# A change to a kernel

A Trainium2 kernel in Tile. Each change is traced through the code before it is run; then its result is given, and at the end why.

## The reference

~~~python
import math
import jax
import jax.numpy as jnp
from jax import lax
import numpy as np
D_MODEL = 1024
BATCH = 1
SEQ = 2048
DEPTH = 1
HEAD_DIM = 64
A_Q_HEADS = 8
A_KV_HEADS = 2
A_WINDOW = 128
B_GROUPS = ((128, 1), (512, 4), (2048, 16))
B_HEADS_PER_GROUP = 8
A_WIDTH = A_Q_HEADS * HEAD_DIM
B_WIDTH = B_HEADS_PER_GROUP * HEAD_DIM
N_BRANCHES = 2
N_BUCKETS = 32
MAX_DISTANCE = 1024
REL_HEADS = A_Q_HEADS + len(B_GROUPS) * B_HEADS_PER_GROUP
PROJ_SIZES = (A_WIDTH, A_KV_HEADS * HEAD_DIM, A_KV_HEADS * HEAD_DIM,
              len(B_GROUPS) * B_WIDTH, len(B_GROUPS) * B_WIDTH, len(B_GROUPS) * B_WIDTH,
              A_WIDTH, B_WIDTH, N_BRANCHES * D_MODEL)
IN_WIDTH = sum(PROJ_SIZES)
EPS = 1e-6
NEG_INF = -1e30
kernel_name = "hybrid_gated_window_dilated_attention_block"
def rms_norm(x, gain):
    xf = x.astype(jnp.float32)
    y = xf * lax.rsqrt(jnp.mean(xf * xf, axis=-1, keepdims=True) + EPS)
    return (y * gain.astype(jnp.float32)).astype(x.dtype)
def t5_bucket(rel):
    half = N_BUCKETS // 2
    max_exact = half // 2
    ret = (rel > 0).astype(jnp.int32) * half
    n = jnp.abs(rel)
    nf = jnp.maximum(n, max_exact).astype(jnp.float32)
    large = max_exact + (jnp.log(nf / max_exact) / math.log(MAX_DISTANCE / max_exact)
                         * (half - max_exact)).astype(jnp.int32)
    large = jnp.minimum(large, half - 1)
    return ret + jnp.where(n < max_exact, n, large)
def banded_attention(q, k, v, half_window, stride, bias_table, sink):
    bsz, L, H, dh = q.shape
    KV = k.shape[2]
    G = H // KV
    blk = half_window
    nb = -(-L // blk)
    Lp = nb * blk
    pad = Lp - L
    qb = jnp.pad(q, ((0, 0), (0, pad), (0, 0), (0, 0))).reshape(bsz, nb, blk, KV, G, dh)
    def windows(t):
        tp = jnp.pad(t, ((0, 0), (blk, blk + pad), (0, 0), (0, 0))).reshape(bsz, nb + 2, blk, KV, dh)
        return jnp.concatenate([tp[:, :-2], tp[:, 1:-1], tp[:, 2:]], axis=2)
    kw = windows(k)
    vw = windows(v)
    scores = jnp.einsum('bnqkgd,bnmkd->bkgnqm', qb, kw).astype(jnp.float32)
    qi = jnp.arange(blk)
    mi = jnp.arange(3 * blk)
    rel = mi[None, :] - blk - qi[:, None]
    bias = bias_table[t5_bucket(rel * stride)]
    bias = bias.transpose(2, 0, 1).reshape(KV, G, 1, blk, 3 * blk).astype(jnp.float32)
    blocks = jnp.arange(nb)[:, None, None] * blk
    qpos = blocks + qi[None, :, None]
    kpos = blocks - blk + mi[None, None, :]
    valid = (kpos >= 0) & (kpos < L) & (jnp.abs(kpos - qpos) <= half_window)
    logits = jnp.where(valid, scores + bias, NEG_INF)
    lse = jax.nn.logsumexp(logits, axis=-1)
    if sink is not None:
        lse = jnp.logaddexp(lse, sink.astype(jnp.float32).reshape(KV, G, 1, 1))
    probs = jnp.exp(logits - lse[..., None])
    out = jnp.einsum('bkgnqm,bnmkd->bnqkgd', probs.astype(v.dtype), vw)
    out = out.reshape(bsz, Lp, H, dh)[:, :L]
    lse = lse.transpose(0, 3, 4, 1, 2).reshape(bsz, Lp, H)[:, :L]
    return out, lse
def dilated_group(q, k, v, window, dilation, bias_table):
    bsz, S, H, dh = q.shape
    L = S // dilation
    def to_sub(t):
        return t.reshape(bsz, L, dilation, H, dh).transpose(0, 2, 1, 3, 4).reshape(bsz * dilation, L, H, dh)
    out, lse = banded_attention(to_sub(q), to_sub(k), to_sub(v), window // (2 * dilation),
                                dilation, bias_table, None)
    out = out.reshape(bsz, dilation, L, H, dh).transpose(0, 2, 1, 3, 4).reshape(bsz, S, H, dh)
    lse = lse.reshape(bsz, dilation, L, H).transpose(0, 2, 1, 3).reshape(bsz, S, H)
    return out, lse
def head_rms_norm(t, gain):
    return rms_norm(t, gain)
def setup_inputs(seed: int = 0) -> dict:
    key = jax.random.key(seed)
    ks = jax.random.split(key, 16)
    f32 = jnp.float32
    x = jax.random.normal(ks[0], (BATCH, SEQ, D_MODEL), f32)
    norm_gain = 1.0 + 0.02 * jax.random.normal(ks[1], (DEPTH, D_MODEL), f32)
    w_in = jax.random.normal(ks[2], (DEPTH, D_MODEL, IN_WIDTH), f32) * D_MODEL ** -0.5
    q_norm_a = 1.0 + 0.02 * jax.random.normal(ks[3], (DEPTH, HEAD_DIM), f32)
    k_norm_a = 1.0 + 0.02 * jax.random.normal(ks[4], (DEPTH, HEAD_DIM), f32)
    q_norm_b = 1.0 + 0.02 * jax.random.normal(ks[5], (DEPTH, HEAD_DIM), f32)
    k_norm_b = 1.0 + 0.02 * jax.random.normal(ks[6], (DEPTH, HEAD_DIM), f32)
    sink_a = 0.5 * jax.random.normal(ks[7], (DEPTH, A_Q_HEADS), f32)
    rel_bias = 0.5 * jax.random.normal(ks[8], (N_BUCKETS, REL_HEADS), f32)
    w_branch_a = jax.random.normal(ks[9], (DEPTH, A_WIDTH, D_MODEL), f32) * A_WIDTH ** -0.5
    w_branch_b = jax.random.normal(ks[10], (DEPTH, B_WIDTH, D_MODEL), f32) * B_WIDTH ** -0.5
    b_merge = 0.1 * jax.random.normal(ks[11], (DEPTH, N_BRANCHES, D_MODEL), f32)
    w_out = jax.random.normal(ks[12], (DEPTH, D_MODEL, D_MODEL), f32) * D_MODEL ** -0.5
    return {"x": x, "norm_gain": norm_gain, "w_in": w_in, "q_norm_a": q_norm_a,
            "k_norm_a": k_norm_a, "q_norm_b": q_norm_b, "k_norm_b": k_norm_b,
            "sink_a": sink_a, "rel_bias": rel_bias, "w_branch_a": w_branch_a,
            "w_branch_b": w_branch_b, "b_merge": b_merge, "w_out": w_out}
def reference(x, norm_gain, w_in, q_norm_a, k_norm_a, q_norm_b, k_norm_b, sink_a,
              rel_bias, w_branch_a, w_branch_b, b_merge, w_out):
    bsz, S, D = x.shape
    n_groups = len(B_GROUPS)
    scale = HEAD_DIM ** -0.5
    split_idx = [int(i) for i in np.cumsum(PROJ_SIZES)[:-1]]
    for layer in range(DEPTH):
        h = rms_norm(x, norm_gain[layer])
        proj = h @ w_in[layer]
        qa, ka, va, qb, kb, vb, ga, gb, mg = jnp.split(proj, split_idx, axis=-1)
        qa = head_rms_norm(qa.reshape(bsz, S, A_Q_HEADS, HEAD_DIM), q_norm_a[layer]) * scale
        ka = head_rms_norm(ka.reshape(bsz, S, A_KV_HEADS, HEAD_DIM), k_norm_a[layer])
        va = va.reshape(bsz, S, A_KV_HEADS, HEAD_DIM)
        ya, _ = banded_attention(qa, ka, va, A_WINDOW, 1, rel_bias[:, :A_Q_HEADS], sink_a[layer])
        ya = ya.reshape(bsz, S, A_WIDTH) * jax.nn.silu(ga)
        qb = head_rms_norm(qb.reshape(bsz, S, n_groups, B_HEADS_PER_GROUP, HEAD_DIM), q_norm_b[layer]) * scale
        kb = head_rms_norm(kb.reshape(bsz, S, n_groups, B_HEADS_PER_GROUP, HEAD_DIM), k_norm_b[layer])
        vb = vb.reshape(bsz, S, n_groups, B_HEADS_PER_GROUP, HEAD_DIM)
        outs = []
        lses = []
        for g, (window, dilation) in enumerate(B_GROUPS):
            c0 = A_Q_HEADS + g * B_HEADS_PER_GROUP
            o, l = dilated_group(qb[:, :, g], kb[:, :, g], vb[:, :, g], window, dilation,
                                 rel_bias[:, c0:c0 + B_HEADS_PER_GROUP])
            outs.append(o)
            lses.append(l)
        alpha = jax.nn.softmax(jnp.stack(lses, axis=0), axis=0)
        yb = jnp.sum(alpha[..., None].astype(x.dtype) * jnp.stack(outs, axis=0), axis=0)
        yb = yb.reshape(bsz, S, B_WIDTH) * jax.nn.silu(gb)
        br_a = ya @ w_branch_a[layer]
        br_b = yb @ w_branch_b[layer]
        gates = jax.nn.sigmoid(mg.reshape(bsz, S, N_BRANCHES, D).astype(jnp.float32)
                               + b_merge[layer].astype(jnp.float32)).astype(x.dtype)
        merged = gates[:, :, 0] * br_a + gates[:, :, 1] * br_b
        x = x + merged @ w_out[layer]
    return x
_drawn_inputs = setup_inputs
def setup_inputs(seed=0):
    import zlib
    import numpy as np
    out = dict(_drawn_inputs(seed))
    spreads = {}
    factors = {'norm_gain': 8.0,
     'q_norm_a': 8.0,
     'k_norm_a': 8.0,
     'q_norm_b': 8.0,
     'k_norm_b': 8.0,
     'sink_a': 8.0,
     'rel_bias': 3.027,
     'b_merge': 8.0}
    for name, (base, spread) in spreads.items():
        noise = np.random.default_rng([zlib.crc32(name.encode()), seed]).standard_normal(out[name].shape)
        drawn = base * np.exp(spread * noise) if base else spread * noise
        out[name] = jnp.asarray(drawn.astype(out[name].dtype))
    for name, factor in factors.items():
        out[name] = (out[name] * factor).astype(out[name].dtype)
    return out
~~~

## The kernel

This version passes the check below. Parts that the changes do not touch are left out, as marked.

~~~python
from contextlib import ExitStack
import heapq
import numpy as np
import concourse.bass as bass
import concourse.tile as tile
from concourse import mybir
from concourse.masks import make_identity
# ... lines 8 to 13 stand in the diff
PSUM = bass.MemoryType.PSUM
DRAM = bass.MemoryType.DRAM
S = 2048
D = 1024
NT = S // 128
NCH = D // 128
HD = 64
EPS = 1e-6
DIL = (1, 4, 16)
QKE = 2.0 ** -22
PSC = 2.0 ** 14
VSC = 2.0 ** -20
SX = 2.0 ** 10
SE = S + 256
DCS = (3, 1, 5, 0, 4, 2)
BCS = (0, 4, 1, 5, 2, 6, 3, 7)
def unit_order():
    us = [("A", 0, 0)]
    for p in range(4):
        us.append(("B", p, 1))
        if p == 0:
            us.append(("A", 1, 0))
        us.append(("B", p, 2))
        us.append(("B", p, 0))
    return us
UNITS = unit_order()
NU = len(UNITS)
NPAIR = 8 * NU
EVAC = (0.015, 0.025, 0.099)
NORM = (0.028, 0.136, 0.32, 0.626, 0.744, 0.904, 0.962, 1.033, 1.118)
LS = 2.887
LAGS = {'A': (-0.21, 0.002, 0.019, 0.144, 0.276, 0.337, 0.417), 'B': (-0.156, -0.001, 0.042, 0.169, 0.19, 0.379, 0.525)}
LV = {'A': 1.111, 'B': 1.829}
OUT = 0.007
B_LAST = 0.763
# ... lines 49 to 55 stand in the diff
G_PREP = (5.907, 6.882, 7.102, 7.671, 7.712, 7.812, 7.942)
N_PREP = (6.3, 7.15, 7.753)
B_GAP = (0.25, 0.138, 0.231)
Y_FREE = 0.15
Y_MAX = (0.026, 0.815, 0.839)
X_SQ = (5.098, 1.401, 9.779, 2.051)
X_CH = (9.3, 2.65, 1.024, 0.955, 1.155, 1.305)
X_ST = (1.3, 0.179)
X_G = (7.5, 15.282, 45.87)
X_GP = (2.1, 5.694, 7.094, 7.694, 8.894, 10.194)
X_W = (14.0, 38.0, 48.0, 1.1, 4.8, 5.2, 6.3, 0.6, 50.255)
X_WARM = (24, 16, 16, 16, 12)
X_TH = (0.8, 2.173, 3.5)
T_Y = (2.0, 0.8, 1.6, 1.5, 4.0, 26.0, 0.5, 1.3, 2.1, 1.6, 2.0)
T_P = ((0, 0.0, 0.03), (1, 3.0, 50.0), (2, 56.0, 75.0), (3, 82.0, 102.0), (4, 108.5, 128.3))
T_O = ((0, 62.0, 84.0), (1, 136.4, 154.0), (2, 136.9, 164.6), (3, 183.9, 190.0))
T_G = (143.4, 174.8, 176.0, 177.4)
T_S = (2.0, 11.0, 0.85, 1.6, 0.75, 1.5, 0.9, 1.3, 0.8)
T_H = (157.4, 2.0, 0.02)
T_GATE = (0.1, 0.1, 0.9, 1.0, 1.0)
T_W = (0.3, 5.5, 1.1, 8.5, 0.9, 14.0, 14.7, 16.2, 0.9, 0.8)
T_B = (20.0, 6.5, 1.55, 0.8)
T_BR = (7.0, 0.95, 20.0, 9.0, 34.0)
T_A = (0.3, 0.2, 1.5, 0.8, 1.2)
T_M = (16.0, 14.0, 2.0, 2.0, 1.0)
T_OUT = (0.1, 0.1, 1.431, 2.0)
FILLS = ((2, None, (2, 2, 4, 5)), (3, 0, (8, 9, 10, 12)), (4, 1, (17, 18, 20, 21)), (5, 2, (24, 25, 26, 28)), (6, 3, (32, 35, 37, 38)), (7, 4, (40, 41, 42, 44)), (9, 6, (57, 59, 60, 61)), (10, 7, (64, 65, 66, 68)), (11, 10, (88, 89, 90, 92)), (8, 13, (116, 116, 118, 118)))
XT_BUFS = 14
RING = 576
KQ_COPY = 0.45
V_SLOTS = 14
PT_BUFS = 4
N_BIAS_A = 384
N_BIAS_B = 256
def block_kernel(tc, x, w_units, w_gate, w_mrg, w_brn, w_out, w_bra, gain, qkg, sink, bias_a, bias_b, b_merge, out):
    nc = tc.nc
    V = nc.vector
    A = nc.scalar
    G = nc.gpsimd
    T = nc.tensor
    es = ExitStack()
    cst = es.enter_context(tc.tile_pool(name="cst", bufs=1))
    xs = ExitStack()
    xp = xs.enter_context(tc.tile_pool(name="xp", bufs=1, side="right"))
    wp = es.enter_context(tc.tile_pool(name="wp", bufs=2))
    us = es.enter_context(tc.tile_pool(name="us", bufs=1))
    main = ExitStack()
    sm = main.enter_context(tc.tile_pool(name="sm", bufs=4))
    ubuf = us.tile([128, 192], F32, name="ubuf")
    ucount = [0]
    def ucol():
        ucount[0] += 1
        return ubuf[:, ucount[0] - 1:ucount[0]]
    dr = es.enter_context(tc.tile_pool(name="dr", bufs=1, space=DRAM))
    done = set()
    idf = cst.tile([128, 128], F32, name="idf")
    make_identity(nc, idf[:])
    ones = cst.tile([128, 128], F32, name="ones")
    V.memset(ones[:], 1.0)
    XH = xp.tile([128, NCH, SE], F16, name="XH")
    XL = xp.tile([128, NCH, SE], F16, name="XL")
    gn = cst.tile([128, NCH], F32, name="gn")
    def pow2(mx, name):
        m = sm.tile([128, 1], F32, name="pw_m")
        V.tensor_scalar(m[:], mx, 2.0 ** -14, None, OP.max)
        p = sm.tile([128, 1], F32, name="pw_p")
        V.tensor_scalar(p[:].bitcast(I32), m[:].bitcast(I32), 0x7F800000, None, OP.bitwise_and)
        r = sm.tile([128, 1], F32, name="pw_r")
        V.reciprocal(r[:], p[:])
        s = ucol()
        inv = ucol()
        V.tensor_scalar(s[:], r[:], 2.0 ** 14, None, OP.mult)
        V.tensor_scalar(inv[:], p[:], 2.0 ** -14, None, OP.mult)
        return s, inv
    wtiles = {}
    def raw_tile():
        return wp.tile([128, NCH, 384], F32, name="wraw", bufs=1)
    def w_load(u, parts=(0, 1, 2, 3)):
        if u not in wtiles:
            wtiles[u] = [raw_tile()]
# ... lines 136 to 144 left out
    held = [False, True]
    def norm_sum(sq, n=4):
        if held[0]:
            return None
        held[0] = held[1]
        ps = norm_bank[0]()
        T.matmul(ps[:, 0:n], lhsT=ones[:], rhs=sq, start=True, stop=True)
        return ps[:, 0:n]
    def norm_pow(ps):
        held[0] = False
# ... lines 155 to 165 left out
    def w_square(u, i):
        raw = wtiles[u][0]
        if i == 0:
            wtiles[u] += [wp.tile([128, NCH, 384], F16, name="wh"), wp.tile([128, NCH, 384], F16, name="wl"),
# ... lines 170 to 174 left out
        ps = norm_sum(wtiles[u][3][:])
# ... lines 176 to 179 left out
        raw, wh, wl, ps = wtiles[u]
        s, inv = norm_pow(ps)
        wtiles[u] = [raw, s, inv, wh, wl]
    def w_hi(u, i):
# ... lines 184 to 186 left out
        A.activation(wh[:, c, :n], raw[:, c, :n], AF.Copy, scale=s[:])
# ... lines 188 to 238 left out
    s_p = main.enter_context(tc.tile_pool(name="sp", bufs=3, space=PSUM))
    pt_p = main.enter_context(tc.tile_pool(name="pt", bufs=1, space=PSUM))
    norm_bank = [lambda: pt_p.tile([128, 512], F32, name="pt")]
# ... lines 242 to 244 left out
    def tproj(ps, wh, wl, c0, q, nch=NCH, XHt=XH, XLt=XL, ch0=0):
        for f in tproj_list(ps, wh, wl, c0, q, nch, XHt, XLt, ch0):
            f()
    def tproj_list(ps, wh, wl, c0, q, nch=NCH, XHt=XH, XLt=XL, ch0=0):
# ... lines 249 to 251 left out
        for ch in range(ch0, ch0 + nch):
            for w, xx in ((wh, XHt), (wh, XLt), (wl, XHt)):
                i = len(out)
                out.append(lambda w=w, xx=xx, ch=ch, i=i: T.matmul(
                    ps[:], lhsT=w[:, ch, c0:c0 + 128], rhs=xx[:, ch, ts], start=(i == 0), stop=(i == n - 1)))
        return out
    gw = {}
    def g_load(c, raw=None, parts=(0, 1)):
# ... lines 260 to 263 left out
        gw[c] = [raw]
    def g_gain(c, i):
        v = gw[c][0][:, 4 * i:4 * i + 4, :]
        G.tensor_tensor(v, v, gn[:, 4 * i:4 * i + 4].unsqueeze(2).to_broadcast([128, 4, 128]), OP.mult)
    def g_square(c):
        pool = gp if c > 1 else sp0
        bufs = 1 if c > 1 else 2
        gh = pool.tile([128, NCH, 128], F16, name="gh", bufs=bufs)
        gl = pool.tile([128, NCH, 128], F16, name="gl", bufs=bufs)
        sq = sm.tile([128, 1], F32, name="gsq")
        A.activation(gh[:], gw[c][0], AF.Square, accum_out=sq[:])
        gw[c] += [gh, gl, sq]
    def g_sum(c):
        ps = norm_sum(gw[c][3][:], 1)
        if ps is None:
            return False
        gw[c][3] = ps
    def g_pow(c):
        raw, gh, gl, ps = gw[c]
# ... lines 283 to 285 left out
        gw[c] = (gh, gl, ih, raw, s)
    def g_hi(c):
        gh, gl, ih, raw, s = gw[c]
        A.activation(gh[:], raw, AF.Copy, scale=s[:])
    def g_lo(c):
        gh, gl, ih, raw, s = gw[c]
        V.scalar_tensor_tensor(gl[:], raw, s[:], gh[:], OP.mult, OP.subtract)
        done.add(("g", c))
    def g_step(c, q):
        assert ("g", c) in done
        gh, gl, ih = gw[c][:3]
        m = None if c < 8 else 4 + c
        ps = pj_p.tile([128, 512], F32, name="pj")
        return tproj_list(ps, gh, gl, 0, q), gate_steps(ps, c, q, ih, m)
    def gate_steps(ps, c, q, ih, m):
# ... lines 301 to 308 left out
        def gate():
            if m is None:
                V.scalar_tensor_tensor(th[0][:], th[0][:], 1.0, ps[:], OP.add, OP.mult)
        def store():
# ... lines 313 to 315 left out
        return tanh, gate, store
    heap, seq = [], [0]
    def at(t, f, *args):
        seq[0] += 1
        heapq.heappush(heap, (t, seq[0], f, args))
    now = [0.0]
    def until(t):
        while heap and heap[0][0] <= t:
            now[0], _, f, args = heapq.heappop(heap)
            f(*args)
    def chain(steps):
        steps = sorted(steps, key=lambda e: e[0])
        done = [0]
        def go(k):
            if done[0] < k or steps[k][1](*steps[k][2:]) is False:
                at(now[0] + .04, go, k)
            else:
                done[0] = k + 1
        for k, e in enumerate(steps):
# ... lines 335 to 356 left out
    def x_square(t):
# ... lines 358 to 360 left out
        jk = sp0.tile([128, D], F16, name="jk")
# ... lines 362 to 373 left out
    def x_turn(t, h):
        xps[t, h] = ps = s_p.tile([128, 4, 128], F32, name="s")
        for c in range(4):
            cc = 4 * h + c
            T.transpose(ps[:, c, :], xts[t][:, 128 * cc:128 * cc + 128], idf[:])
    def x_hi(t, h):
        A.activation(XH[:, 4 * h:4 * h + 4, 128 * t:128 * t + 128], xps[t, h][:], AF.Copy)
# ... lines 381 to 400 left out
    def warm(n):
        ps = pv_p.tile([128, 512], F32, name="pv")
        v = ones[:].bitcast(F16)
        for _ in range(n):
            T.matmul(ps[:, 0:256], lhsT=v[:, 0:128], rhs=v, start=True, stop=True)
# ... lines 406 to 435 left out
    for c in range(3):
# ... lines 437 to 439 left out
        chain([(b + X_GP[0] * i, g_gain, c, i) for i in range(2)]
              + [(b + d, f, c) for d, f in zip(X_GP[1:], (g_square, g_sum, g_pow, g_hi, g_lo))])
    at(X_W[0], w_load, 0)
    steps = [(X_W[2] + X_W[4], w_sum, 0), (X_W[2] + X_W[5], w_pow, 0)]
    for i in range(4):
        steps += [(X_W[1] + 1.9 * i, w_gain, 0, i), (X_W[2] + X_W[3] * i, w_square, 0, i),
                  (X_W[2] + X_W[6] + X_W[3] * i, w_hi, 0, i), (X_W[2] + X_W[6] + X_W[7] + X_W[3] * i, w_lo, 0, i)]
    chain(steps)
# ... lines 448 to 468 left out
    wk = main.enter_context(tc.tile_pool(name="wk", bufs=2, reuse_waits="tile"))
# ... lines 470 to 525 left out
    ring = wk.tile([128, 6, 2 * RING], F16, name="kq", bufs=1)
    blocks = [0]
    vring = wk.tile([128, V_SLOTS, 2, 130], F16, name="vt", bufs=1)
    vfree = list(range(V_SLOTS))
    G.memset(vring[:, :, :, HD:HD + 1], 2.0 ** -14)
    class Pair:
# ... lines 532 to 535 left out
        def matmuls(self, i):
# ... lines 537 to 540 left out
            for ch in range(NCH):
                for lhs, rhs in ((h, un.wh), (h, un.wl), (lo, un.wh)):
                    k = len(out)
                    out.append(lambda lhs=lhs, rhs=rhs, ch=ch, k=k: T.matmul(
                        ps[:, :384], lhsT=lhs[:, ch, :], rhs=rhs[:, ch, :], start=(k == 0), stop=(k == 23)))
            return out
        def plan(self, e):
            for i in range(2):
                for d, f in zip(EVAC, (self.evac_qk, self.v_hi, self.v_lo)):
                    at(e[i] + d, f, i)
            steps = (self.square, self.stats, self.newton, self.scale, self.gain, self.hi, self.lo, self.swap, self.turn)
            for d, f in zip(NORM, steps):
                at(e[1] + d, f)
        def evac_qk(self, i):
            if i == 0:
                self.rw = wk.tile([128, 640], F32, name="rw")
            n = self.nh * HD
            A.activation(self.rw[:, n * i:n * i + n], self.ps[i][:, :n], AF.Copy)
        def v_hi(self, i):
# ... lines 560 to 565 left out
            A.activation(vt[:, :nv, 0:HD], psv, AF.Copy, scale=VSC)
# ... lines 567 to 572 left out
        def square(self):
            n = 2 * self.nh * HD
            self.sp = wk.tile([128, 2, 6, 2, HD], F16, name="spl")
            self.sq = self.sp[:].rearrange("p a b c d -> p (a b c d)").bitcast(F32)
# ... lines 577 to 596 left out
        def hi(self):
            n = 2 * self.nh
            self.q = self.rw[:, :n * HD].rearrange("p (s h e) -> p s h e", s=2, e=HD)
            A.activation(self.sp[:, :, :self.nh, 0, :], self.q, AF.Copy)
        def lo(self):
            sp, nh = self.sp, self.nh
            V.tensor_tensor(sp[:, :, :nh, 1, :], self.q, sp[:, :, :nh, 0, :], OP.subtract)
        def swap(self):
            sp, nh, nq = self.sp, self.nh, self.un.nq
            for i in range(2):
                G.tensor_copy(sp[:, i, nh:, :, :], sp[:, i, nq:nh, ::-1, :])
        def turn(self):
            un = self.un
            for i, (r, c) in enumerate(self.subsets):
# ... lines 611 to 613 left out
                nc.sync.dma_start_transpose(out=ring[:, :, o:o + 128], in_=self.sp[:, i].rearrange("p a b c -> p (a b c)"))
                un.kq[r, c] = ring, o
                if un.shift and c % 4 == 0:
                    at(now[0] + KQ_COPY, self.edge, r, c, o)
        def edge(self, r, c, o):
            un = self.un
            if c:
                e = RING * (o < RING) + 512
                A.activation(ring[:, :un.nq, e:e + 64], ring[:, :un.nq, o:o + 64], AF.Copy)
            elif un.n == 4:
                A.activation(ring[:, :, o + 512:o + 576], ring[:, :, o:o + 64], AF.Copy)
                un.kq[r, 4] = ring, o + 512
            else:
                first = wk.tile([128, 6, 64], F16, name="kq0", bufs=1)
                A.activation(first[:], ring[:, :, o:o + 64], AF.Copy)
                un.kq[r, un.n] = first, 0
            if c and c + 4 == un.n:
                A.activation(ring[:, :un.nq, o + 512:o + 576], un.kq[r, un.n][0][:, :un.nq, :], AF.Copy)
    class Item:
# ... lines 633 to 651 left out
        def plan(self, s):
            un = self.un
            steps = (self.room, self.logits, self.maxima, self.exps, self.hi, self.lo, self.turn)
            for d, f in zip(LAGS[un.kind], steps):
# ... lines 656 to 661 left out
        def room(self):
            un, W, w = self.un, self.W, self.width
            pr = wk.tile([128, 768], F32, name="pr")
# ... lines 665 to 669 left out
        def logits(self):
# ... lines 671 to 685 left out
            for j in range(2):
# ... lines 687 to 689 left out
                for kt, k0, k1 in runs:
                    for v in range(2):
                        T.matmul(self.sv[j][:, o:o + k1 - k0], lhsT=q[:, h, qo:qo + 128],
                                 rhs=kt[:, un.nq + kh + v * un.nk, k0:k1], start=(v == 0), stop=(v == 1))
                    o += k1 - k0
        def stat(self, j):
            un = self.un
            if un.kind == "A" or un.g == 0:
                return un.nm[:, self.i, self.h0 + j:self.h0 + j + 1]
            return self.z[:, j, 65:66]
        def maxima(self):
            un, W = self.un, self.W
            if not (un.kind == "A" or un.g == 0):
                self.z = wk.tile([128, 2, 66], F32, name="z", bufs=6)
            for j in range(2):
                V.tensor_tensor_reduce(out=self.pv[:, j, self.p0:self.p0 + W], in0=self.sv[j],
                                       in1=un.bias[:, self.h0 + j, self.b0:self.b0 + W],
                                       scale=ISIG[un.br][:], scalar=3.0e38, op0=OP.add, op1=OP.min,
                                       accum_out=self.stat(j))
        def exps(self):
            for j in range(2):
                v = self.pv[:, j, self.p0:self.p0 + self.W]
                A.activation(v, v, AF.Exp, bias=self.stat(j), scale=-1.0)
        def hi(self):
            n = 2 * len(self.segs)
            self.sp = wk.tile([128, 1536], F16, name="p2", bufs=3)[:, :256 * n]
            A.activation(self.sp[:, :128 * n], self.pr, AF.Copy, scale=PSC)
        def lo(self):
            n = 2 * len(self.segs)
            V.scalar_tensor_tensor(self.sp[:, 128 * n:], self.pr, PSC, self.sp[:, :128 * n], OP.mult, OP.subtract)
        def turn(self):
            n = 2 * len(self.segs)
            pt = wk.tile([128, 1536], F16, name="pt16", bufs=PT_BUFS)[:, :256 * n]
            pt = pt.rearrange("p (a b) -> p a b", b=128)
            nc.sync.dma_start_transpose(out=pt, in_=self.sp)
            self.ph, self.pl = pt[:, :n, :], pt[:, n:, :]
        def values(self):
            un, n = self.un, len(self.segs)
            self.po = pv_p.tile([128, 2, 72], F32, name="pv")
            for j in range(2):
                vh = 0 if un.kind == "A" else j
                for k, (p, c0, w) in enumerate(((self.ph, 0, HD + 1), (self.ph, 66, HD), (self.pl, 0, HD + 1))):
                    for s, key in enumerate(self.segs):
                        T.matmul(self.po[:, j, :w], lhsT=p[:, n * j + s, :], rhs=un.v[key][:, vh, c0:c0 + w],
                                 start=(k == 0 and s == 0), stop=(k == 2 and s == n - 1))
            for r, c in self.segs:
                un.uses[r, c] -= 1
                if not un.uses[r, c]:
                    vfree.append(un.slot[r, c])
        def z_load(self):
            un, q = self.un, self.i // 2
            assert all(("z", un.idx, g, r, i) in done for g in (1, 2) for r in range(DIL[g]) for i in range(16 // DIL[g]))
            un.t[q] = zz = wk.tile([128, 3, 2, 2, 66], F32, name="zz")
            for gg in range(2):
                nc.sync.dma_start(
                    out=zz[:, 1 + gg],
                    in_=zd[un.idx][gg, 256 * q:256 * q + 256, :].rearrange("(b p) (h f) -> p b h f", p=128, h=2))
        def out(self, T0):
            un = self.un
            if un.kind == "A":
                q, b = divmod(self.i, 4)
                if q not in un.t:
                    un.t[q] = wk.tile([128, 4, 4, 66], F32, name="zz")
                A.activation(un.t[q][:, b, self.h0:self.h0 + 2, 0:65], self.po[:, :, 0:65], AF.Copy)
                if b == 3 and self.h0 == 2:
                    a_merge(T0, un, un.t[q], q)
            elif un.g == 0:
                q, b = divmod(self.i, 2)
                A.activation(un.t[q][:, 0, b, :, 0:65], self.po[:, :, 0:65], AF.Copy)
                if b == 1:
                    b_merge_q(T0, un, un.t[q], q)
            else:
                A.activation(self.z[:, :, 0:65], self.po[:, :, 0:65], AF.Copy)
                at(T0 + .1, self.z_store)
        def z_store(self):
            un = self.un
            dst = zd[un.idx][un.g - 1].rearrange("(j d) f -> d j f", d=un.d)[
                self.r, 128 * self.i:128 * self.i + 128, :]
            nc.scalar.dma_start(out=dst, in_=self.z[:].rearrange("p h f -> p (h f)"))
            done.add(("z", un.idx, un.g, self.r, self.i))
    class YPart:
        def __init__(self, chunk, q, y):
            self.chunk, self.q, self.y = chunk, q, y
        def load(self):
            assert ("gt", self.chunk, self.q) in done
# ... lines 775 to 796 stand in the diff
            V.tensor_reduce(ymx[:, k:k + 1], self.o[:], AX.X, OP.max, apply_absolute_value=True)
        def store(self):
            nc.sync.dma_start(out=ytd[self.chunk][:, 512 * self.q:512 * self.q + 512], in_=self.o[:])
        def max1(self):
            self.m = sm.tile([128, 1], F32, name="ym")
            V.tensor_reduce(self.m[:], ymx[:, 4 * self.chunk:4 * self.chunk + 4], AX.X, OP.max)
            V.tensor_tensor(self.m[:], self.m[:], self.m[:], OP.mult)
        def max2(self):
            ps = norm_sum(self.m[:], 1)
            if ps is None:
                return False
            self.m = ps
        def max3(self):
            ys[self.chunk], yi[self.chunk] = norm_pow(self.m)
    def a_merge(t, un, za, q):
        j = un.idx
        nm, den = un.nm[:, 4 * q:4 * q + 4, :], za[:, :, :, 64]
        sh = [128, 4, 4]
        n2, e1, e2 = (sm.tile(sh, F32, name=f"am_{k}", bufs=2) for k in "nef")
        sd = sm.tile(sh, F32, name="am_sd", bufs=2)
        def exponents():
            V.tensor_tensor(n2[:], nm, nsnk[:, 4 * j:4 * j + 4].unsqueeze(1).to_broadcast(sh), OP.min)
            V.tensor_tensor(e1[:], n2[:], nm, OP.subtract)
            V.tensor_tensor(e2[:], n2[:], snk[:, 4 * j:4 * j + 4].unsqueeze(1).to_broadcast(sh), OP.add)
        def exps():
            A.activation(e1[:], e1[:], AF.Exp)
            A.activation(e2[:], e2[:], AF.Exp)
        def factors():
            V.tensor_tensor(sd[:], den, e1[:], OP.mult)
            V.tensor_tensor(sd[:], sd[:], e2[:], OP.add)
            V.reciprocal(sd[:], sd[:])
            V.scalar_tensor_tensor(e1[:], e1[:], un.wsc[:], sd[:], OP.mult, OP.mult)
        def product(c):
            y = wk.tile([128, 4, 2, HD], F32, name="ya")
            hs = slice(2 * c, 2 * c + 2)
            G.tensor_tensor(y[:], za[:, :, hs, 0:HD], e1[:, :, hs].unsqueeze(3).to_broadcast([128, 4, 2, HD]), OP.mult)
            YPart(2 * j + c, q, y[:].rearrange("p b h e -> p b (h e)")).plan(t + A_MERGE[3 + c] + A_MERGE[5])
        for d, f in zip(A_MERGE, (exponents, exps, factors)):
            at(t + d, f)
        for c in range(2):
            at(t + A_MERGE[3 + c], product, c)
    def b_merge_q(t, un, zz, q):
        j = un.idx
        wscs = wb[j].unsqueeze(2).unsqueeze(3).to_broadcast([128, 3, 2, 2])
        nm = zz[:, :, :, :, 65]
        den = zz[:, :, :, :, 64]
        s1 = [128, 2, 2]
        mn, sd = (sm.tile(s1, F32, name=f"bm_{k}", bufs=2) for k in "ns")
        e, ed = (sm.tile([128, 3, 2, 2], F32, name=f"bm_{k}", bufs=2) for k in "ed")
        def collect():
            G.tensor_copy(zz[:, 0, :, :, 65], un.nm[:, 2 * q:2 * q + 2, :])
        def exponents():
            V.tensor_reduce(mn[:], nm.rearrange("p g b h -> p b h g"), AX.X, OP.min)
            V.tensor_tensor(e[:], mn[:].unsqueeze(1).to_broadcast([128, 3, 2, 2]), nm, OP.subtract)
        def exps():
            A.activation(e[:], e[:], AF.Exp)
        def factors():
            V.tensor_tensor(ed[:], e[:], den, OP.mult)
            V.tensor_reduce(sd[:], ed[:].rearrange("p g b h -> p b h g"), AX.X, OP.add)
            V.reciprocal(sd[:], sd[:])
            V.tensor_tensor(e[:], e[:], wscs, OP.mult)
            V.tensor_tensor(e[:], e[:], sd[:].unsqueeze(1).to_broadcast([128, 3, 2, 2]), OP.mult)
        def products():
            for g in range(3):
                zv = zz[:, g, :, :, 0:HD]
                G.tensor_tensor(zv, zv, e[:, g].unsqueeze(3).to_broadcast([128, 2, 2, HD]), OP.mult)
        def sums():
            if q % 2 == 0:
                un.y = wk.tile([128, 4, 128], F32, name="ya")
            y = un.y[:, 2 * (q % 2):2 * (q % 2) + 2, :].rearrange("p b (h e) -> p b h e", e=HD)
            V.tensor_tensor(y, zz[:, 0, :, :, 0:HD], zz[:, 1, :, :, 0:HD], OP.add)
            V.tensor_tensor(y, y, zz[:, 2, :, :, 0:HD], OP.add)
            if q % 2:
                YPart(4 + j, q // 2, un.y).plan(t + B_MERGE[5] * (B_LAST if t > NPAIR + 1 else 1))
        for d, f in zip(B_MERGE, (collect, exponents, exps, factors, products, sums)):
            at(t + d * (B_LAST if t > NPAIR + 1 else 1), f)
    psq = us.tile([128, 16], F32, name="psq")
    pre = {}
    def window(u):
        v = raw_tile()[:].rearrange("p a b -> p (a b)")
# ... lines 877 to 883 left out
        A.activation(v, v, AF.Square, accum_out=psq[:, 2 * k + half:2 * k + half + 1])
# ... lines 885 to 893 left out
        ps = pj_p.tile([128, 512], F32, name="pj")
# ... lines 895 to 897 left out
    for u in range(NU + 1):
        t = 8 * u
        steps = [(t + W_STEP[0] + B_GAP[0] * i, w_load, u + 1, (i,)) for i in range(4)]
        for i in range(4):
            steps += [(t + W_STEP[2] - W_STEP[6] + W_STEP[3] * i, w_gain, u + 1, i),
# ... lines 903 to 905 left out
        chain(steps + [(t + d, f, u + 1) for d, f in zip(W_MAX, (w_sum, w_pow))])
    for c, u, slots in FILLS:
# ... lines 908 to 915 left out
        chain([(t + G_PREP[1] + .1 * i, g_gain, c, i) for i in range(2)]
              + [(t + d, f, c) for d, f in zip(G_PREP[2:], (g_square, g_sum, g_pow, g_hi, g_lo))])
# ... lines 918 to 931 left out
    while t < NPAIR or heap or any(k >= t for k in fill):
        u, j = divmod(t, 8)
        steps = [(f, args) for f, *args in fill.pop(t, [])]
        if u < NU:
# ... lines 936 to 942 left out
            e = [t + 3.9 / (7.8 + 5.2 * len(steps)), t + 7.8 / (7.8 + 5.2 * len(steps))]
# ... lines 944 to 954 left out
        streams += [(5.2 / (7.8 * (u < NU) + 5.2 * len(steps)), f, None, args) for f, args in steps]
# ... lines 956 to 976 left out
    held[1] = False
    norm_bank[0] = lambda: ps_p.tile([128, 512], F32, name="fps")
    wtp = fin.enter_context(tc.tile_pool(name="wt", bufs=1))
    wt = [wtp.tile([128, 7, 4, 512], F16, name=f"wt{k}") for k in range(2)]
# ... lines 981 to 999 left out
    def y_hi(c, q):
        A.activation(YS[q][0][:, c, :], ygs[c, q], AF.Copy, scale=ys[c][:])
# ... lines 1002 to 1042 left out
    mtd = [dr.tile([4, 128, 7, 4, 2, 128], F16, name=f"mtd{k}") for k in range(2)]
    bw, ms = {}, {}
    def split(hi, lo, v, scale):
        return (lambda: A.activation(hi, v, AF.Copy, scale=scale[:]),
# ... lines 1047 to 1072 left out
    def br_tiles(i):
        n = 384 if i < 2 else 256
        bw[i] += [wp.tile([128, NCH, n], F16, name=k) if i < 2 else f2b.tile([128, NCH, n], F16, name=k, bufs=1)
                                   for k in ("wh", "wl")]
    def br_split(i, c):
        raw, wh, wl = bw[i]
        A.activation(wh[:, c, :], raw[:, c, :], AF.Copy, scale=rho[c][:])
# ... lines 1080 to 1087 left out
    def gate_pair(n, q):
# ... lines 1089 to 1093 left out
        for k in range(2):
# ... lines 1095 to 1098 left out
            def store(g=g, k=k):
# ... lines 1100 to 1102 left out
            at(e + T_GATE[4], store)
# ... lines 1104 to 1119 left out
    def x_sums(t, c):
# ... lines 1121 to 1124 left out
        def hi(v, i):
            A.activation(xsum(i, c)[0], v, AF.Copy, scale=0.25)
# ... lines 1127 to 1130 left out
        steps = ((whole, v1, c, 1024), (whole, v2, c + 4, 1024), (V.tensor_tensor, v2, v1, v2, OP.add), (hi, v2, 0),
# ... lines 1132 to 1134 left out
        for k, (f, *args) in enumerate(steps):
            at(t + T_S[2] * k, f, *args)
    tw = {}
    def w_sums(t, n):
        u = NU + 1 + n
        def begin():
# ... lines 1141 to 1143 left out
            t2 = [yq.tile([128, 512], F32, name="yq")[:].bitcast(F16).rearrange("p (b c d) -> p b c d", b=2, c=4) for _ in range(2)]
# ... lines 1145 to 1149 left out
            for k, (b, o, x, y) in enumerate(((T1, o1, b12, b11), (T3, o3, b22, b12), (T2, o2, b22, o1), (N4, o4, b21, o2))):
# ... lines 1151 to 1155 left out
                at(now[0] + (T_S[3] if n else .72) * k, lambda o=o, x=x, y=y: V.tensor_tensor(o, x, y, OP.subtract))
                at(now[0] + T_S[3] * k + T_S[4], lambda h=h, o=o, q4=q4: A.activation(h, o, AF.Copy, scale=q4[:]))
                at(now[0] + T_S[3] * k + T_S[5], low)
        at(t, begin)
    def gate_group(n):
# ... lines 1161 to 1176 left out
        def products(ps, x, bl):
            mm = []
            for ch in range(4):
                for k, w in ((0, 0), (1, 0), (0, 1)):
                    i = len(mm)
                    mm.append(lambda ch=ch, k=k, w=w, i=i: T.matmul(
                        ps[:], lhsT=weight(bl, ch)[w], rhs=xblock(x, ch)[k], start=(i == 0), stop=(i == 11)))
            return mm
        def copy(o, ps, scale):
            A.activation(o, whole(ps), AF.Copy, scale=scale)
# ... lines 1187 to 1190 left out
        def gate(o, v, k, q, late):
            at(now[0] + late, lambda: A.activation(o, v, AF.Tanh, bias=bmh[:, 8 * k + dc:8 * k + dc + 1], scale=ims[n][:]))
            at(now[0] + late + T_S[6], lambda: nc.sync.dma_start(out=whole(mgd[2 * dc + k][:, 512 * q:512 * q + 512]), in_=o))
        def two(ps):
            d = tile_()
            plus(d, ps, a, 1.0)
            gate(d, d, 0, 0, T_S[8])
        steps = ((A11, B11, lambda ps: copy(a, ps, 1.0)), (A12, B21, two), (S1, T1, lambda ps: copy(b, ps, 16.0)),
                 (S2, T2, lambda ps: (plus(c, ps, a, 16.0), add(a, b, c))),
                 (S3, T3, lambda ps: (plus(c, ps, c, 16.0), add(b, b, c), gate(b, b, 1, 2, T_S[7]))),
                 (S4, B22, lambda ps: (plus(a, ps, a, 4.0), gate(a, a, 1, 0, T_S[8]))),
                 (A22, N4, lambda ps: (plus(c, ps, c, 4.0), gate(c, c, 0, 2, T_S[8]))))
        for k, (x, bl, f) in enumerate(steps):
# ... lines 1204 to 1229 left out
    def y_tiles():
        YS[0] = [y0.tile([128, 8, 512], F16, name=f"Y0{k}") for k in range(2)]
# ... lines 1232 to 1252 left out
    for q, pool in ((1, yp), (2, yp2)):
        YS[q] = [pool.tile([128, 8, 512], F16, name=f"Y{q}{k}") for k in range(2)]
    gates, kept = {}, {}
    def a_blocks(t0, ch, qp):
        a11, a21, a12, a22 = kept[ch, qp], kept[ch, qp + 2], kept[ch + 4, qp], kept[ch + 4, qp + 2]
        t = f2.tile([128, 512], F32, name="ms", bufs=1)[:]
        def store(mm, b):
# ... lines 1260 to 1262 left out
        def put(b, v):
            mm = f2.tile([128, 4, 2, 128], F16, name="mm", bufs=4)
# ... lines 1265 to 1268 left out
            at(now[0] + T_A[4], store, mm, b)
            yield
        V.tensor_tensor(t, a21, a22, OP.add)
        after = {1: (a21, a11, a21, OP.subtract), 2: (t, t, a11, OP.subtract), 4: (a12, a12, t, OP.subtract)}
# ... lines 1273 to 1282 left out
    def m_load(pool, g, bufs):
        assert all(("m", g // 4, ch, b) in done for ch in range(4) for b in range(7))
        ms[g] = pool.tile([128, 7, 4, 2, 128], F16, name="M", bufs=bufs)
# ... lines 1286 to 1307 left out
    steps = [(0, 0), (1, 0), (2, 0), (0, 2), (1, 2), (3, 0), (2, 2), (3, 2)] + [(i, q) for p in (4, 6) for q in (0, 2) for i in (p, p + 1)]
    steps += [(i, q) for p in (0, 4) for q in (1, 3) for i in range(p, p + 4)]
    t = clock[0]
    for k in range(3):
        at(t + T_H[2] + T_Y[9] * k, gate_load, BCS[steps[k][0]], steps[k][1])
# ... lines 1313 to 1317 left out
    for k, (i, q) in enumerate(steps):
        e = branch_pair(i, BCS[i], q)
        if k + 3 < len(steps):
            at(e + T_GATE[3], gate_load, BCS[steps[k + 3][0]], steps[k + 3][1])
# ... lines 1322 to 1329 left out
        if k == 13:
            YS[3] = [y0.tile([128, 8, 512], F16, name=f"Y0{j}") for j in range(2)]
# ... lines 1332 to 1348 left out
    def product_list(ps, a, b, m, cols=slice(0, 512)):
        mm = []
        for ch in range(4):
            for k, w in ((0, 0), (0, 1), (1, 0)):
                i = len(mm)
                mm.append(lambda ch=ch, k=k, w=w, i=i: T.matmul(
                    ps[:, :cols.stop - cols.start], lhsT=m[:, a, ch, k, :], rhs=wt[w][:, b, ch, cols], start=(i == 0), stop=(i == 11)))
        return mm
    def group(g):
# ... lines 1358 to 1361 left out
        def copy(p, ps):
            A.activation(p[:], ps[:], AF.Copy, scale=i_o[:])
# ... lines 1364 to 1367 left out
        def store(i, h):
            nc.sync.dma_start(out=out[128 * g + 1024 * i:128 * g + 1024 * i + 128, 512 * h:512 * h + 512],
                              in_=xr[g, i, h][:])
        later = ((A11, B11, lambda ps: (copy(p1, ps), add(x11, p1))),
                 (S1, T1, lambda ps: (copy(p5, ps), add(x12, p5), add(x22, p5))),
                 (S2, T2, lambda ps: (plus(u2, ps, p1), add(x12, u2))),
                 (S3, T3, lambda ps: (plus(u3, ps, u2), add(x21, u3), add(x22, u3), store(1, 1))),
                 (A12, B21, lambda ps: (plus(x11, ps, x11), store(0, 0))),
                 (S4, B22, lambda ps: (plus(x12, ps, x12), store(0, 1))),
                 (A22, N4, lambda ps: (plus(x21, ps, x21), store(1, 0))))
# ... lines 1378 to 1421 left out
def _layout(x, norm_gain, w_in, q_norm_a, k_norm_a, q_norm_b, k_norm_b, sink_a, rel_bias,
# ... lines 1423 to 1443 left out
    return [x[0], w_units, w_gate, w_mrg, w_brn, wo, w_bra, norm_gain.reshape(NCH, 128).T, qkg, sink_a, bias_a, bias_b, bm]
_INS = ["x", "w_units", "w_gate", "w_mrg", "w_brn", "w_out", "w_bra", "gain", "qkg", "sink", "bias_a", "bias_b", "b_merge"]
def kernel(**inputs):
# ... lines 1447 to 1450 left out
    for name, a in zip(_INS, _layout(**{k: np.asarray(v) for k, v in inputs.items()})):
        a = np.ascontiguousarray(a)
        arrays[f"in_{name}_dram"] = a
        args.append(nc.dram_tensor(f"in_{name}_dram", a.shape, mybir.dt.from_np(a.dtype), kind="ExternalInput").ap())
    args.append(nc.dram_tensor("out_0_dram", (S, D), F32, kind="ExternalOutput").ap())
# ... lines 1456 to 1459 left out
~~~

## The check

Each version is built for the chip and then run in the instruction-level simulator with its race detector on. The run must end, and the outputs must be finite and agree with the reference within bounds. A version can fail by a data race, a semaphore race, a deadlock, NaN or inf, wrong values, a read of memory that it has not written, or a refusal by the build. The simulator fills memory that was never written with NaN and refuses most reads of bytes that still belong to an earlier tile. Tile gives a tile its slot at its first write; tiles of one tag take their slots in the order in which the code first writes them, while other ready work may be reordered; a deadlock over slots is found when the kernel is built. The race detector takes semaphore waits and drains, with what follows from them, as order. Queue order serves between TensorE's matmuls and transposes, except in the row-tile case below; on another engine it does not order a compute instruction's write after an earlier compute instruction's read, whatever the distance. It also counts as data races, when nothing orders them, two engines on one PSUM bank and 32-partition quadrant, reads included; two matmuls from different row tiles of one tiling mode into one bank and quadrant; and two Pool instructions in which different Q7 cores both read or both write the same 16 partitions, the cores being counted from each operand's start partition. A wait on an engine's compute instruction covers its earlier compute instructions. Most reads of SBUF or PSUM bytes last written under another tensor's name are refused, padding included.

## Change 1, to the kernel above

~~~diff
--- before.py
+++ after.py
@@ -8,6 +8,7 @@
 F32 = mybir.dt.float32
 F16 = mybir.dt.float16
 I32 = mybir.dt.int32
+U16 = mybir.dt.uint16
 AF = mybir.ActivationFunctionType
 OP = mybir.AluOpType
 AX = mybir.AxisListType
@@ -49,7 +50,7 @@
 DRAIN = 0.8
 A_MERGE = (0.085, 0.258, 0.51, 0.671, 1.503, 0.761)
 B_MERGE = (-0.037, 0.133, 0.333, 0.507, 0.665, 1.053)
-Y_PART = (-0.097, 0.483, 0.709, 0.893, 0.943)
+Y_PART = (-0.097, 0.483, 0.53, 0.78, 0.84, 0.893, 0.943)
 GATE = (-0.123, -0.064, 0.329)
 W_STEP = (0.1, 0.465, 1.9, 0.445, 4.197, 0.146, 0.342)
 W_MAX = (3.762, 3.892)
@@ -775,22 +776,24 @@
             self.o = gp.tile([128, 512], F32, name="yo", bufs=3)
             nc.sync.dma_start(out=self.o[:], in_=gtd[self.chunk][:, 512 * self.q:512 * self.q + 512])
         def plan(self, t):
-            steps = [(t + d, f) for d, f in zip(Y_PART, (self.load, self.turn, self.gate, self.top, self.store))]
+            steps = [(t + d, f) for d, f in zip(Y_PART, (self.load, self.halves, self.turn, self.join, self.gate, self.top, self.store))]
             if self.q == 3:
-                steps += [(t + Y_PART[3] + d, f) for d, f in zip(Y_MAX, (self.max1, self.max2, self.max3))]
+                steps += [(t + Y_PART[5] + d, f) for d, f in zip(Y_MAX, (self.max1, self.max2, self.max3))]
             chain(steps)
+        def halves(self):
+            self.sp = wk.tile([128, 1536], F16, name="p2", bufs=3)
+            v = self.y.rearrange("p b c -> p (b c)").bitcast(U16).rearrange("p (c k) -> p k c", k=2)
+            A.activation(self.sp[:, :1024].bitcast(U16).rearrange("p (k c) -> p k c", k=2), v, AF.Copy)
         def turn(self):
-            if held[0]:
-                return False
-            held[0] = True
-            self.ps = pt_p.tile([128, 512], F32, name="pt")
-            for b in range(4):
-                T.transpose(self.ps[:, 128 * b:128 * b + 128], self.y[:, b, :], idf[:])
-        def free(self):
-            held[0] = False
+            self.pt = wk.tile([128, 1536], F16, name="pt16", bufs=PT_BUFS)
+            nc.sync.dma_start_transpose(out=self.pt[:, :1024].bitcast(U16).rearrange("p (a b) -> p a b", b=128),
+                                        in_=self.sp[:, :1024].bitcast(U16))
+        def join(self):
+            self.yt = self.y.rearrange("p b c -> p (b c)")
+            v = self.yt.bitcast(U16).rearrange("p (c k) -> p k c", k=2)
+            A.activation(v, self.pt[:, :1024].bitcast(U16).rearrange("p (k c) -> p k c", k=2), AF.Copy)
         def gate(self):
-            at(now[0] + Y_FREE, self.free)
-            V.scalar_tensor_tensor(self.o[:], self.ps[:], gw[self.chunk][2][:], self.o[:],
+            V.scalar_tensor_tensor(self.o[:], self.yt, gw[self.chunk][2][:], self.o[:],
                                    OP.mult, OP.mult)
         def top(self):
             k = 4 * self.chunk + self.q
~~~

### Trace

1. The diff, hunk by hunk.
- Hunk 1 adds the name `U16`.
- Hunk 2 grows `Y_PART` from five offsets to seven; index 5 holds 0.893, the old index 3.
- Hunk 3, `plan`: `halves` and `join` enter the chain, and the `Y_MAX` steps hang on `Y_PART[5]`.
- Hunk 3, `halves`: takes a `wk` tile of tag "p2" (3 slots); a ScalarE Copy moves the 16-bit halves of fp32 `y` into two uint16 planes.
- Hunk 3, `turn`: the four PE transposes into PSUM tag "pt" and the `held` lock go; a tile of tag "pt16" (4 slots) and one SP DMA transpose of uint16 come.
- Hunk 3, `join`: a ScalarE Copy interleaves the planes back into the bytes of `y` (tag "ya").
- Hunk 3, `gate`: reads `self.yt` in SBUF in place of PSUM; `free` is removed.

2. Does `halves` split the words as intended? `y` is [128, 4, 128] fp32, flat 512 words, 1024 uint16. The view `"p (c k) -> p k c", k=2` reads element 2c+k. The output `"p (k c) -> p k c"` writes column 512k+c of `sp`. Word c=0 gives columns 0 and 512, c=300 gives 300 and 812, c=511 gives 511 and 1023. All 1024 columns are written, and columns 1024 to 1535 are not read by `turn`. The step of 2 stays inside the partition's row. The split is a bijection.

3. Does the DMA transpose give the old layout? The output view is [128, 8, 128] over 1024 columns. The form is that of `Item.turn`, whose blocks `p[:, n * j + s, :]` serve as `lhsT` with keys on partitions, so `out[f, a, t] = in[t, 128a + f]`. With a = 4k+b the source column is 512k + 128b + f, half k of `y[t, b, f]`. Block a=0 is half 0 of b=0, a=5 is half 1 of b=1, a=7 is half 1 of b=3. So `pt[f, 512k + 128b + t]` holds half k of `y[t, b, f]`. `join` reads `pt` as k, c with c = 128b+t and writes uint16 element 2c+k of `yt`, hence `yt[f, 128b+t] = y[t, b, f]`. The removed code wrote `ps[:, 128*b:128*b+128]` as the transpose of `y[:, b, :]`, the same thing. The layouts agree.

4. Do the ScalarE copies keep the bits? The Trainium skill, "ScalarE: Activation LUTs", gives fp32 as the internal type. A uint16 value up to 65535 lies below 2^24 and converts exactly both ways with the default scale and bias. Patterns that would be NaN as fp16 are plain integers under the U16 view on both sides of both copies. Whether the builder admits uint16 operands on `activation`, the Trainium skill does not say; this stays open as a build risk, with no printed line that triggers a refusal.

5. Is the uint16 DMA transpose legal? The Trainium skill, "DMA: Bandwidth & Descriptors", asks for an HWDGE issuer, an SBUF destination, a partition count that is a multiple of 16, 32-byte alignment and a 2-byte dtype, naming bf16 and fp16. The issuer is `nc.sync`, the destination starts at column 0 of an SBUF tile, there are 128 partitions, and both sides are 2-byte with no cast. uint16 meets the size and is not among the named types, so this is a second open point. The same page warns of two transposing streams in flight; `Pair.turn`, `Item.turn` and the new `turn` all issue from `nc.sync`, one stream.

6. Who writes before each read? `y` is written whole before `plan`: `product` writes `y[:]` on GpSimd, and `sums` writes blocks 0-1 at even q and 2-3 at odd q, planning only at odd q. `halves` reads it under the same tile. `join` overwrites bytes that `halves` read, on the same engine, where queue order does not count. The chain is `halves` → DMA (waits on the write of `sp`) → `join` (waits on the DMA's completion), so the write follows the read through semaphores. `gate` on VectorE reads `yt` after `join`, a tracked dependency on one tile. Both of its SBUF inputs and its scalar start at partition 0, one quadrant.

7. Can "p2" deadlock? An Item holds a slot from `hi` (0.276 A, 0.19 B) to `turn` (0.417, 0.525). A YPart holds one from 0.483 to 0.53. A new first write needs one of the three slots to be free. The Item spacing is set in lines left out. From `PT_BUFS = 4` and a B lifetime of 1.829 − 0.525 = 1.3, the spacing is not much below a third; with a window of at most 0.335, two Items plus one YPart fill three slots. Two YParts of one `a_merge` lie 1.503 − 0.671 = 0.83 apart and do not overlap. The count fits three.

8. Can "pt16" deadlock? This tag is tighter. An Item holds a slot from `turn` to `values`: 0.69 for A, 1.3 for B if `LV` counts from the same origin. A YPart adds a hold of 0.78 − 0.53 = 0.25. At a spacing of 0.5, three B Items are live and the YPart is the fourth, which fits. At a denser spacing a fifth first write would wait on the SP queue for the release of the oldest Item, whose `values` matmuls need only that Item's earlier transpose, the V slots and a "pv" bank. PE instructions ahead of them wait on `Pair.turn` transposes, which could sit behind the waiting DMA on SP; this is a stall unless a cycle closes. The spacing lines are left out, and the printed lines show no cycle.

9. Does "ya" live longer? It has 2 slots. Before, its last reader was the PE transpose at +0.483; now it is `gate` at +0.84. In `a_merge`, with t as origin, `product(0)` writes at 0.671 and plans at 1.432, so `gate` is at 2.272. `product(1)` writes at 1.503 with `gate` at 3.104. The next q's `product(0)` reuses the first slot at Δ+0.671 and needs Δ > 1.6; its `product(1)` needs Δ + 1.503 > 3.104, the same bound. The old bound was 1.24. An A unit has 16 blocks times 2 head pairs, 8 Items per q, spread over 8 time units, so Δ is near 2. For B, `un.y` is taken at even q, one tile per four blocks, again near 2 apart, and is read last 0.84 after the odd `sums`. Two slots hold.

10. What goes with the removed block? The `held` lock guarded the single "pt" PSUM bank between YPart and `norm_sum`. `turn` no longer touches that bank; `norm_sum` still sets and `norm_pow` still clears the flag. `Y_FREE` is left unused. Steps that returned False earlier now run sooner, inside `chain`, which keeps their order. No wait that another user needs is lost. Space does not grow: both tags keep shape [128, 1536] F16 and their slot counts.

11. Weighing. The move is bit-exact, the layout matches, and no pool grows. The possible faults are a refusal of uint16 on the DMA transpose or on `activation`, met first at build, and then a slot cycle on "pt16"; neither is certain from the printed lines. The riskiest new access is `join` writing over `y`, closed by its read of `self.pt`, which waits on `dma_start_transpose`, itself behind `halves`. The version should pass.

Verdict before the run: it passes the check (chance of passing: 66 in 100).

### Result

The version passed the check.

## Why change 1 passed

A near version produced NaN or inf:

~~~text
NonfiniteError: p2_2498 has 2102 nan elements, 1.60369873046875%
~~~

From that version to this one:

~~~diff
--- before.py
+++ after.py
@@ -787,5 +787,6 @@
         def turn(self):
             self.pt = wk.tile([128, 1536], F16, name="pt16", bufs=PT_BUFS)
-            nc.sync.dma_start_transpose(out=self.pt[:, :1024].rearrange("p (a b) -> p a b", b=128), in_=self.sp[:, :1024])
+            nc.sync.dma_start_transpose(out=self.pt[:, :1024].bitcast(U16).rearrange("p (a b) -> p a b", b=128),
+                                        in_=self.sp[:, :1024].bitcast(U16))
         def join(self):
             self.yt = self.y.rearrange("p b c -> p (b c)")
~~~

The change carries fp32 `y` through a 2-byte DMA transpose as two planes of raw 16-bit halves, so it holds only while every access to those halves treats them as integers. `halves` views `self.sp`, `join` views `self.pt` and `turn` views both through `.bitcast(U16)`, although both tiles are declared F16.

The weakest place is the DMA in `turn`. The near version passed `in_=self.sp[:, :1024]` without the bitcast, and its run stopped with "p2_2498 has 2102 nan elements, 1.60369873046875%". That share of 2102 gives 131072 elements, 128 × 1024: exactly the columns that `halves` writes, so no unwritten memory is involved. The rule comes from the message: the simulator stops the run when this source, viewed as F16, holds NaN patterns. As fp16, 2046 of the 65536 patterns are NaN. The low halves, 65536 elements of near-random mantissa bits, should give about 2046; 2102 fits, so these are likely the source.

`in_=self.sp[:, :1024].bitcast(U16)` closes this in the passing version. `Item.turn` transposes tag "p2" as F16 safely because `hi` and `lo` write real, finite fp16 values there.

Whether an F16 transpose would alter NaN patterns on a chip is not run. The Trainium skill, "DMA: Bandwidth & Descriptors", names only bf16 and fp16 for the transpose, and the simulator pass does not settle uint16 there.

The trace in hindsight. Step 4 decided it by seeing that NaN-like fp16 patterns are integers under the U16 view, but it applied this to the two copies only. Step 5 treated U16 on the DMA purely as a build risk and missed that this bitcast is what keeps the NaN check quiet; step 11 ranked the overwrite in `join` as riskiest instead.



Steps 7, 8 and 9 rested on Item spacing from left-out lines and on a guessed origin for `LV`. The result settles that the build admits uint16 on `activation` and `dma_start_transpose`, and that "p2", "pt16" and "ya" form no slot cycle.

To carry over. When fp32 words are split into 16-bit halves held in an F16 tile, check that every access, both sides of the DMA included, uses the integer view; low halves read as fp16 contain NaN patterns.
